# A change to a kernel

A Trainium2 kernel in Tile. Each change is traced through the code before it is run; then its result is given, and at the end why.

## The inputs

From the reference program:

~~~python
D_MODEL = 1024
BATCH = 1
SEQ = 1024
DEPTH = 1
HEAD_DIM = 64
BLOCK_Q = 128
N_SB_HEADS = 4
DIL_PATTERNS = ((128, 1), (512, 4), (2048, 16))
N_DIL_GROUPS = len(DIL_PATTERNS)
N_DIL_HEADS = 4
N_FOX_HEADS = 4
N_DIFF_HEADS = 4
DIFF_QK_DIM = HEAD_DIM // 2
N_BRANCH = 4
BRANCH_WIDTH = 4 * HEAD_DIM
D_FF = 4 * D_MODEL
RMS_EPS = 1e-6
N_ALIBI = N_DIL_GROUPS * N_DIL_HEADS + N_DIFF_HEADS
SB_W = N_SB_HEADS * HEAD_DIM
DIL_W = N_DIL_GROUPS * N_DIL_HEADS * HEAD_DIM
FOX_W = N_FOX_HEADS * HEAD_DIM
DIFF_QK_W = N_DIFF_HEADS * 2 * DIFF_QK_DIM
DIFF_V_W = N_DIFF_HEADS * HEAD_DIM
GATE_W = N_BRANCH * D_MODEL
SPLIT_SIZES = (SB_W,) * 3 + (DIL_W,) * 3 + (FOX_W,) * 3 + (N_FOX_HEADS,) + (DIFF_QK_W, DIFF_QK_W, DIFF_V_W) + (GATE_W,)
D_IN = sum(SPLIT_SIZES)
SPLIT_OFFSETS = tuple(sum(SPLIT_SIZES[:i + 1]) for i in range(len(SPLIT_SIZES) - 1))
kernel_name = 'hybrid_gated_four_mixer_decoder'
_drawn_inputs = setup_inputs
def setup_inputs(seed: int = 0) -> dict:
    key = jax.random.key(seed)
    ks = jax.random.split(key, 16)
    nrm = lambda k, shape, scale: jax.random.normal(k, shape, jnp.float32) * scale
    return {
        'x': nrm(ks[0], (BATCH, SEQ, D_MODEL), 1.0),
        'mix_norm_g': 1.0 + nrm(ks[1], (DEPTH, D_MODEL), 0.05),
        'w_in': nrm(ks[2], (DEPTH, D_MODEL, D_IN), D_MODEL ** -0.5),
        'b_forget': jax.random.uniform(ks[3], (DEPTH, N_FOX_HEADS), jnp.float32, 1.0, 4.0),
        'lambda_q1': nrm(ks[4], (DEPTH, DIFF_QK_DIM), 0.1),
        'lambda_k1': nrm(ks[5], (DEPTH, DIFF_QK_DIM), 0.1),
        'lambda_q2': nrm(ks[6], (DEPTH, DIFF_QK_DIM), 0.1),
        'lambda_k2': nrm(ks[7], (DEPTH, DIFF_QK_DIM), 0.1),
        'diff_norm_g': 1.0 + nrm(ks[8], (DEPTH, HEAD_DIM), 0.05),
        'w_branch': nrm(ks[9], (DEPTH, N_BRANCH, BRANCH_WIDTH, D_MODEL), BRANCH_WIDTH ** -0.5),
        'w_out': nrm(ks[10], (DEPTH, D_MODEL, D_MODEL), D_MODEL ** -0.5),
        'mlp_norm_g': 1.0 + nrm(ks[11], (DEPTH, D_MODEL), 0.05),
        'w_up': nrm(ks[12], (DEPTH, D_MODEL, D_FF), D_MODEL ** -0.5),
        'w_down': nrm(ks[13], (DEPTH, D_FF, D_MODEL), D_FF ** -0.5),
        'final_norm_g': 1.0 + nrm(ks[14], (D_MODEL,), 0.05),
    }
def setup_inputs(seed=0):
    import zlib
    import numpy as np
    out = dict(_drawn_inputs(seed))
    spreads = {}
    factors = {'lambda_k1': 3.351, 'lambda_q2': 6.506, 'lambda_k2': 6.227, 'diff_norm_g': 2.957}
    for name, (base, spread) in spreads.items():
        noise = np.random.default_rng([zlib.crc32(name.encode()), seed]).standard_normal(out[name].shape)
        drawn = base * np.exp(spread * noise) if base else spread * noise
        out[name] = __import__('jax').numpy.asarray(drawn.astype(out[name].dtype))
    for name, factor in factors.items():
        out[name] = (out[name] * factor).astype(out[name].dtype)
    return out
~~~

## The kernel

This version passes the check below. Parts that the changes do not touch are left out, as marked.

~~~python
# ... lines 1 to 6 stand in the diff
from concourse import mybir
from concourse.masks import make_identity
from concourse._compat import with_exitstack
F32 = mybir.dt.float32
F32R = mybir.dt.float32r
BF16 = mybir.dt.bfloat16
# ... lines 13 to 15 left out
AX = mybir.AxisListType
PSUM = bass.MemoryType.PSUM
# ... lines 18 to 26 stand in the diff
SB_Q, SB_K, SB_V = 0, 256, 512
DIL_Q, DIL_K, DIL_V = 768, 1536, 2304
FOX_Q, FOX_K, FOX_V = 3072, 3328, 3584
DIF_Q, DIF_K, DIF_V = 3844, 4100, 4356
GATE = 4612
SLOPES = [float(np.float32(2.0 ** (-8.0 * j / 16))) for j in range(1, 17)]
# ... lines 33 to 47 stand in the diff
def kernel_body(
    ctx: ExitStack,
# ... lines 50 to 52 left out
    w_in: bass.AP,
# ... lines 54 to 66 left out
    dbg=None,
):
# ... lines 69 to 71 left out
    w_in, w_out, w_up, w_down, w_branch = w_in[0], w_out[0], w_up[0], w_down[0], w_branch[0]
    dram = ctx.enter_context(tc.tile_pool(name="dram", bufs=1, space=DRAM))
    const = ctx.enter_context(tc.tile_pool(name="const", bufs=1))
    wp = ctx.enter_context(tc.tile_pool(name="wp", bufs=1))
    small = ctx.enter_context(tc.tile_pool(name="small", bufs=1))
# ... lines 77 to 89 left out
    def nm(s):
        uid[0] += 1
        return f"{s}_{uid[0]}"
    def wpiece(src, shape, eng=None):
        n = int(np.prod(shape))
        raw = wp.tile([P, 520], F32, tag="wr", bufs=NWR, name=nm("wr"))[:, :n]
        hi = wp.tile([P, 520], F32R, tag="wh", bufs=NWH, name=nm("wh"))[:, :n]
        lo = wp.tile([P, 520], F32R, tag="wl", bufs=NWH, name=nm("wl"))[:, :n]
# ... lines 98 to 111 left out
    def wcols(w, off, n, eng=None):
        kk = 512 // n if n <= 256 else 2
        kk = max(1, kk)
        res = []
        for j in range(NK // kk):
            src = w[j * kk * P:(j + 1) * kk * P, off:off + n].rearrange("(k p) c -> p k c", p=P)
            hi, lo = wpiece(src, (kk, n), eng)
            res += [(hi[:, i], lo[:, i]) for i in range(kk)]
        return res
    def mm3(ps, pairs):
        n = len(pairs)
        for i, ((ah, al), (bh, bl)) in enumerate(pairs):
            nc.tensor.matmul(ps, ah, bh, start=(i == 0), stop=False, skip_group_check=True)
            nc.tensor.matmul(ps, ah, bl, start=False, stop=False, skip_group_check=True)
            nc.tensor.matmul(ps, al, bh, start=False, stop=(i == n - 1), skip_group_check=True)
    def evac_hi(o, i, scale=1.0):
        nc.scalar.activation(o, i, AF.Copy, scale=scale)
    def evac_lo(o, i, hi, scale=1.0):
        if scale == 1.0:
            nc.vector.tensor_sub(o, i, hi.bitcast(F32))
        else:
            nc.vector.scalar_tensor_tensor(o, i, scale, hi.bitcast(F32), op0=ALU.mult, op1=ALU.subtract)
    def rstd_of(ss, n):
        nc.vector.tensor_scalar(ss, ss, 1.0 / n, EPS, op0=ALU.mult, op1=ALU.add)
        rs = small.tile([P, 1], F32, tag="rs", bufs=4, name=nm("rs"))
        with tc.high_priority(offset=EVAC_LEAD):
            nc.gpsimd.tensor_tensor(rs, ss, half_neg, op=ALU.pow)
        return rs
    def rms_rstd(xt, sq, n):
# ... lines 141 to 147 stand in the diff
        for b in range(2):
# ... lines 149 to 156 stand in the diff
    yd_d = [dram.tile([P, T], F32, name=f"yd_{p}") for p in range(2)]
# ... lines 158 to 170 stand in the diff
        ps_t = actx.enter_context(tc.tile_pool(name="ps_t", bufs=2, space=PSUM))
        ps_o = actx.enter_context(tc.tile_pool(name="ps_o", bufs=1, space=PSUM))
        ap_ = actx.enter_context(tc.tile_pool(name="att", bufs=1, reuse_waits="tile"))
        g_bc = ap_.tile([P, D], F32, tag="s", bufs=NS, name="g_bc")
        for t in range(NT):
            xt = ap_.tile([P, D], F32, tag="qk", bufs=NQK, name=nm("xt"))
            nc.sync.dma_start(xt, x[t * P:(t + 1) * P, :])
# ... lines 178 to 186 stand in the diff
                                compare_op=ALU.is_ge, fill=-BIG)
        mask_fox = const.tile([P, P], BF16, name="mask_fox")
        nc.gpsimd.memset(mask_fox, 0.0)
        nc.gpsimd.affine_select(mask_fox, mask_fox, pattern=[[-1, P]], base=0, channel_multiplier=1,
                                compare_op=ALU.is_ge, fill=BIG)
        ones_blk_f = wp.tile([P, P], F32, tag="wr", bufs=NWR, name="ones_blk_f")
# ... lines 193 to 204 left out
        lam_in = wp.tile([P, 520], F32, tag="wr", bufs=NWR, name="lam_in")[:, :128].rearrange("p (a b) -> p a b", a=4)
# ... lines 206 to 237 left out
        def qk_tile(n):
            return ap_.tile([P, T], F32R, tag="qk", bufs=NQK, name=nm(n))
        plan, held = [], []
        def w_next(off, n):
            assert plan[0] == (off, n), (plan[0], off, n)
            plan.pop(0)
            return held.pop() if held else wcols(w_in, off, n)
        def w_prefetch():
            if plan and not held:
                held.append(wcols(w_in, *plan[0]))
        def lin_T(off, evac):
# ... lines 249 to 330 stand in the diff
            return small.tile([P, w], F32, tag="st", bufs=24, name=nm(n))
        def qk_mm(ps, q, k, kl, qs, ks, stop=True):
            nc.tensor.matmul(ps, q[:, qs], k[:, ks], start=True, stop=False, skip_group_check=True)
            nc.tensor.matmul(ps, q[:, qs], kl[:, ks], start=False, stop=stop, skip_group_check=True)
# ... lines 335 to 379 left out
        def causal_pv(o_ps, vt, h, qt, ps_):
            c0 = (qt % 2) * 256
            gr = []
            for kb in range(2 * qt + 2):
                v = vt[:, kb, h]
                bl = [p[:, kb * P:(kb + 1) * P] for p in ps_]
                if kb == 2 * qt + 1:
                    gr.append((v, c0 + P, bl[1:], False, True))
                else:
                    gr.append((v, c0, bl, kb == 0, False))
# ... lines 390 to 412 stand in the diff
                for th in range(2):
                    o_ps = ps_o.tile([P, 512], F32, tag="o", name=nm("o"))
                    for qt in (2 * th, 2 * th + 1):
                        rows = []
                        for i in (2 * qt, 2 * qt + 1):
                            w = (i + 1) * P
                            sg, kp = s_tile("sg"), s_tile("kp")
# ... lines 420 to 464 left out
            cq = small.tile([P, 4, NT], F32, name="cq")
# ... lines 466 to 502 left out
        def proj_diff(pr):
            res = []
            for off, scale, pat in ((DIF_Q + pr * P, -(32 ** -0.5), (0, 1, 0, 1)), (DIF_K + pr * P, 1.0, (0, 0, 1, 1))):
                st_ = ap_.tile([P, 2, T], F32R, tag="v", bufs=3, name=nm("dst"))
                st = (st_[:, 0], st_[:, 1])
                def ev(th, ps):
                    sl = slice(th * 512, th * 512 + 512)
                    evac_hi(st[0][:, sl], ps, scale)
                    evac_lo(st[1][:, sl], ps, st[0][:, sl], scale)
# ... lines 512 to 518 stand in the diff
                        nc.scalar.dma_start(ms[m][32 * j:32 * j + 32].bitcast(F32),
                                          st[pat[j]][32 * m:32 * m + 32].bitcast(F32))
                res.append(ms)
            return res
        def attend_diff(pr, qs, ks, vt):
# ... lines 524 to 560 left out
        def diff_norm(pr, th):
# ... lines 562 to 570 left out
            def later():
# ... lines 572 to 577 left out
                nc.scalar.activation(r0, r0, AF.Exp, scale=-0.5)
                nc.vector.tensor_mul(m, m, r0)
                nc.vector.tensor_mul(m, m, r0)
                nc.vector.tensor_scalar(m, m, -0.5, 1.5, op0=ALU.mult, op1=ALU.add)
                nc.vector.tensor_mul(m, m, r0)
# ... lines 583 to 593 stand in the diff
                nc.vector.tensor_scalar_mul(bias, dist_c if g == 2 else dist_w, slope)
                for th in range(2):
                    o_ps = ps_o.tile([P, 512], F32, tag="o", name=nm("o"))
                    for qt in (2 * th, 2 * th + 1):
                        s2 = s_tile("s")
                        c0 = (qt % 2) * 256
                        bl = []
                        for j in range(2):
# ... lines 602 to 604 left out
                            else:
                                n = 256
# ... lines 607 to 613 stand in the diff
                            nc.scalar.activation(s, s, AF.Exp, scale=-1.0, bias=mn, accum_out=l)
                            bl.append([s[:, c * P:(c + 1) * P] for c in range(n // P)])
                        i = 2 * qt
                        if g == 2:
                            gr = [(vt[:, i, h], c0, bl[0], True, True), (vt[:, i + 1, h], c0 + P, bl[1], True, True)]
# ... lines 619 to 626 left out
        def dil_stats(g, mnl):
            ps = ps_t.tile([P, 512], F32, tag="t", name=nm("stp"))
            nc.tensor.transpose(ps[:64, :P], mnl.rearrange("p a h b -> p (a h b)"), ident)
            sb = small.tile([64, P], F32, tag="stt", bufs=2, name=nm("stt"))
            nc.scalar.copy(sb, ps[:64, :P])
            nc.scalar.dma_start(st_d[g].rearrange("a h (b p) -> (a h b) p", p=P), sb)
        def dil_weights():
# ... lines 634 to 651 left out
            for g in range(3):
                nc.vector.tensor_sub(mns[g], mns[g], mall)
                nc.scalar.activation(mns[g], mns[g], AF.Exp, scale=-1.0)
                nc.vector.tensor_mul(ls[g], ls[g], mns[g])
            nc.vector.tensor_add(ls[0], ls[0], ls[1])
            nc.vector.tensor_add(ls[0], ls[0], ls[2])
            nc.vector.reciprocal(ls[1], ls[0])
# ... lines 659 to 671 stand in the diff
                            nc.sync.dma_start(w[64 * h:64 * h + 64],
                                              dw_d[g, 2 * p + h:2 * p + h + 1, sl].to_broadcast([64, 512]))
                        nc.vector.tensor_mul(o, o, w)
                        if acc is None:
                            acc = o
# ... lines 677 to 764 stand in the diff
    gm_c = ctx.enter_context(ExitStack())
    gm = gm_c.enter_context(tc.tile_pool(name="gm", bufs=1, reuse_waits="tile"))
    sums_x1 = [gm.tile([P, NK * 512], F32, name=f"mg_{th}") for th in range(2)]
    merged = [[s[:, dm * 512:(dm + 1) * 512] for s in sums_x1] for dm in range(NK)]
    with tc.tile_pool(name="gate", bufs=1, reuse_waits="tile") as gp:
# ... lines 770 to 773 left out
        def split_y(n):
            ys = []
            for p in range(2):
                hi = gp.tile([P, T], F32R, tag="ysp", bufs=6, name=nm("yh"))
                lo = gp.tile([P, T], F32R, tag="ysp", bufs=6, name=nm("yl"))
                for th in range(2):
                    sl = slice(th * 512, th * 512 + 512)
                    yr = load_y(n, p, th)
                    nc.scalar.copy(hi[:, sl], yr)
                    nc.vector.tensor_sub(lo[:, sl], yr, hi[:, sl].bitcast(F32))
# ... lines 784 to 801 stand in the diff
            dp = dm - dm % 2
            return wpiece(w_branch[n, :, dp * P:(dp + 2) * P].rearrange("(k p) c -> p k c", p=P), (2, 256))
        def branch(n, dm, th, w, ys, sg):
            sl = slice(th * 512, th * 512 + 512)
# ... lines 806 to 814 left out
            if n != ORDER_N[-1]:
                add(m, m, sg)
            else:
                add(sg, m, sg)
                nc.scalar.copy(mh[th][:, dm], sg)
# ... lines 820 to 825 stand in the diff
                hT_pool_c.close()
                mp = m_ctx.enter_context(tc.tile_pool(name="mp", bufs=1, reuse_waits="tile", side="right"))
                m_ = {(s, th): mp.tile([P, NK, 512], F32R, name=f"m{s}_{th}")
                      for s, th in (("l", 1), ("h", 1), ("h", 0), ("l", 0))}
                mh, ml = ([m_[s, th] for th in range(2)] for s in "hl")
            if i % NK == 0:
                ys = split_y(n)
            if dm % 2 == 0:
                w = w_br(n, dm)
            sgs = nxt
            if i + 1 < len(seq):
# ... lines 837 to 842 stand in the diff
        def load_x1(th):
            for b in (2 * th, 2 * th + 1):
                nc.sync.dma_start(x1[b], x[2 * b * P:2 * (b + 1) * P, :].rearrange("(t p) d -> p t d", p=P))
        def out_proj(b, c, ws):
            cs = slice(c * 256, c * 256 + 256)
            ps = psA.tile([P, 2, 256], F32, tag="a", name=nm("po"))
            for j in range(2):
                th, tk = divmod(2 * b + j, 4)
                ts_ = slice(tk * P, (tk + 1) * P)
# ... lines 852 to 859 left out
        for c in range(3):
            for b in range(2):
                for dm in [left.pop(0) for _ in range(min(len(left), 1 if b else 2))]:
                    if dm % 2 == 0:
                        w = w_br(n, dm)
                    branch(n, dm, 1, w, ys, sgs[dm])
                if b == 0:
                    ws = wcols(w_out, c * 256, 256, nc.vector)
# ... lines 868 to 875 stand in the diff
                ("a22", "t4"))
    x1_d = [dram.tile([P, D], F32, name=f"x1_{t}") for t in range(NT)]
# ... lines 878 to 880 left out
    rwp = rw_c.enter_context(tc.tile_pool(name="rwp", bufs=1, reuse_waits="tile", side="right"))
    tb = {i: [h2a.tile([P, NH, H], F32R, name=f"{i}{s}") for s in "hl"] for i in ("b11", "b21", "b22")}
# ... lines 883 to 893 left out
        xt = x1[t // 2][:, t % 2]
# ... lines 895 to 897 left out
        rs = rstd_of(ss, D)
        xn = rwp.tile([P, D], F32, tag="xn", bufs=1, name=nm("xn"))
        nc.vector.scalar_tensor_tensor(xn, xt, rs, g2_bc, op0=ALU.mult, op1=ALU.mult)
        pss = []
# ... lines 902 to 913 left out
            t1, t2 = (rwp.tile([P, NH, P], F32, tag=i, bufs=2, name=nm(i)) for i in ("t1", "t2"))
# ... lines 915 to 922 left out
        res = {}
        for n, k0, c0 in (("a11", 0, 0), ("a12", NH, 0), ("a22", NH, P), ("a21", 0, P)):
            src = w_up[k0 * P:(k0 + NH) * P, j * 256 + c0:j * 256 + c0 + P].rearrange("(k p) c -> p k c", p=P)
            if j == 1:
                q = wp.tile([P, 520], F32, tag="wr", bufs=NWR, name=nm("wr"))[:, :H]
# ... lines 928 to 935 left out
        o = [wp.tile([P, 520], F32R, tag=s, bufs=NWH, name=nm(s))[:, :H] for s in ("wh", "wl")]
# ... lines 937 to 939 left out
    slots = [[s[:, i * H:(i + 1) * H] for i in range(8)] for s in sums_x1]
# ... lines 941 to 947 left out
        pss = {}
# ... lines 949 to 968 left out
            nc.gpsimd.tensor_add(s1, q["a21"], q["a22"])
            nc.gpsimd.tensor_sub(s2, s1, q["a11"])
            nc.gpsimd.tensor_sub(q["a21"], q["a11"], q["a21"])
        def p1():
            t_["u"] = ctile("u")
            nc.scalar.copy(t_["u"], prod(0, "x", False))
        def p6():
            nc.vector.tensor_add(t_["u"], prod(1, "y", True), t_["u"])
        def p2():
            t_["r11"] = ctile("r11")
            square(t_["r11"], prod(2, "x", True))
            nc.gpsimd.tensor_sub(q["a12"], q["a12"], s2)
# ... lines 981 to 986 left out
        def p3():
            t_["r12"] = ctile("r12")
            nc.vector.tensor_add(t_["r12"], prod(5, "z", True), t_["u"])
            square(t_["r12"], t_["r12"])
# ... lines 991 to 1008 left out
        ws = wcols(w_out, c * 256, 256, eng)
# ... lines 1010 to 1031 left out
    for p_ in ab:
        p_["end"]()
    for j in range(2, NPAIR):
        q2 = load_pair(j + 1) if j + 1 < NPAIR else None
# ... lines 1036 to 1050 left out
            o = wp.tile([P, 520], F32, tag="wr", bufs=NWR, name=nm("br"))[:, :H]
# ... lines 1052 to 1080 left out
        a_, b_ = PRODUCTS[n]
# ... lines 1082 to 1120 left out
        rs = rstd_of(ss, D)
# ... lines 1122 to 1137 left out
    for t, ps in down(0, "x", False):
        nc.scalar.copy(us[t], ps)
    for t, ps in down(5, "z", True):
        add(t, 1, ps)
    for t, ps in down(2, "x", True):
# ... lines 1143 to 1146 left out
    for t, ps in down(4, "w", False):
        add(t + NH, 1, ps)
        early(t, 0)
    for t, ps in down(1, "y", False):
        nc.vector.tensor_add(us[t], ps, us[t])
        nc.gpsimd.tensor_add(x2[t + NH][:, lo_], x2[t + NH][:, lo_], us[t])
    for t, ps in down(3, "y", True):
# ... lines 1154 to 1157 left out
    for t, ps in down(6, "w", True, APART):
# ... lines 1159 to 1163 left out
def kernel(**inputs):
# ... lines 1165 to 1171 left out
    for name in _INS:
        a = _np.ascontiguousarray(inputs[name])
        arrays[f"in_{name}_dram"] = a
        args.append(nc.dram_tensor(f"in_{name}_dram", a.shape, _mybir.dt.from_np(a.dtype), kind="ExternalInput").ap())
    for i, (shape, dtype) in enumerate(_OUTS):
        dt = _mybir.dt.from_np(_np.dtype(dtype))
        args.append(nc.dram_tensor(f"out_{i}_dram", shape, dt, kind="ExternalOutput").ap())
# ... lines 1179 to 1183 left out
~~~

## The check

Each version is built for the chip and then run in the instruction-level simulator with its race detector on. The run must end, and the outputs must be finite and agree with the reference within bounds. A version can fail by a data race, a semaphore race, a deadlock, NaN or inf, wrong values, a read of memory that it has not written, or a refusal by the build. The simulator fills memory that was never written with NaN and refuses most reads of bytes that still belong to an earlier tile. Tile gives a tile its slot at its first write; tiles of one tag take their slots in the order in which the code first writes them, while other ready work may be reordered; a deadlock over slots is found when the kernel is built. The race detector takes semaphore waits and drains, with what follows from them, as order. Queue order serves between TensorE's matmuls and transposes, except in the row-tile case below; on another engine it does not order a compute instruction's write after an earlier compute instruction's read, whatever the distance. It also counts as data races, when nothing orders them, two engines on one PSUM bank and 32-partition quadrant, reads included; two matmuls from different row tiles of one tiling mode into one bank and quadrant; and two Pool instructions in which different Q7 cores both read or both write the same 16 partitions, the cores being counted from each operand's start partition. A wait on an engine's compute instruction covers its earlier compute instructions. Most reads of SBUF or PSUM bytes last written under another tensor's name are refused, padding included.

## Change 1, to the kernel above

~~~diff
--- before.py
+++ after.py
@@ -1,6 +1,6 @@
 import math
 from contextlib import ExitStack
-from itertools import cycle
+from itertools import chain, cycle
 import numpy as np
 import concourse.bass as bass
 import concourse.tile as tile
@@ -18,9 +18,11 @@
 DRAM = bass.MemoryType.DRAM
 P = 128
 T = 1024
+H = 512
 D = 1024
 NT = T // P
 NK = D // P
+NH = NK // 2
 DFF = 4096
 EPS = 1e-6
 BIG = 1e30
@@ -33,15 +35,16 @@
 DIL_SLOPES = (SLOPES[0:4], SLOPES[8:12], SLOPES[12:16])
 DIF_SLOPES = SLOPES[4:8]
 DILATION = (1, 4, 8)
-N_BEFORE = (1, 4, 3, 3, 0, 0, 0, 0, 0, 1, 1, 0)
-N_AFTER = (0, 1, 1, 0, 0, 0, 0, 0, 1, 0, 3, 6)
+N_BEFORE = (0, 2, 2, 1, 3, 2)
+N_AFTER = (0, 1, 0, 0, 0, 0)
 N_MID = (0, 4)
+N_PROD = (16, 11, 11, 11, 11, 12, 12)
+N_TAIL = 16
+NU_DIL = 6
 EVAC_LEAD = 1000
 W_AT = 2
-DW_AT = 2
 NORM_AT = 2
-UORDER = (0, 1, 2, 3, 4, 5)
-ORDER_N = (3, 2, 1, 0)
+ORDER_N = (3, 2, 0, 1)
 NWR, NWH, NS, NPT, NQK = 4, 4, 5, 6, 12
 LAM_INIT = 0.8 - 0.6 * math.exp(0.0)
 @with_exitstack
@@ -141,7 +144,7 @@
         ss = small.tile([P, 1], F32, tag="ss", bufs=4, name=nm("ss"))
         nc.scalar.activation(sq, xt, AF.Square, accum_out=ss)
         return rstd_of(ss, n)
-    def norm_transpose(xt, rs, g_bc, t, hi, lo, xn, pspool, tag):
+    def norm_transpose(xt, rs, g_bc, t, xn, pspool, tag):
         if rs is None:
             rs = rms_rstd(xt, xn, D)
         nc.vector.scalar_tensor_tensor(xn, xt, rs, g_bc, op0=ALU.mult, op1=ALU.mult)
@@ -149,8 +152,7 @@
             ps = pspool.tile([P, 4, P], F32, tag=tag, name=nm("nt"))
             for i in range(4):
                 nc.tensor.transpose(ps[:, i], xn[:, (4 * b + i) * P:(4 * b + i + 1) * P], ident)
-            oh = hi[:, 4 * b:4 * b + 4, t * P:(t + 1) * P]
-            ol = lo[:, 4 * b:4 * b + 4, t * P:(t + 1) * P]
+            oh, ol = (q[:, :, t % 4 * P:(t % 4 + 1) * P] for q in hq[b, t // 4])
             nc.scalar.copy(oh, ps)
             nc.vector.tensor_sub(ol, ps, oh.bitcast(F32))
     ys_d = [[dram.tile([P, T], F32, name=f"ys_{n}_{p}") for p in range(2)] for n in range(4)]
@@ -158,13 +160,127 @@
     dil_d = [[dram.tile([P, T], F32, name=f"dil_{g}_{p}") for p in range(2)] for g in range(3)]
     st_d = [dram.tile([2, 4, T], F32, name=f"st_{g}") for g in range(3)]
     dw_d = dram.tile([3, 4, T], F32, name="dw")
-    gl_d = {}
     cum_d = dram.tile([4, T], F32, name="cum")
     hT_pool = tc.tile_pool(name="hT", bufs=1, side="right")
     hT_pool_c = ctx.enter_context(ExitStack())
     hTp = hT_pool_c.enter_context(hT_pool)
-    hTh = hTp.tile([P, NK, T], F32R, name="hTh")
-    hTl = hTp.tile([P, NK, T], F32R, name="hTl")
+    hq = {(kh, th): [hTp.tile([P, NH, H], F32R, name=f"hT{s}_{kh}{th}") for s in "hl"]
+          for kh in range(2) for th in range(2)}
+    def hT(k, a, n):
+        return tuple(q[:, k % NH, a % H:a % H + n] for q in hq[k // NH, a // H])
+    t_d = {i: [dram.tile([P, NH, H], F32, name=f"{i}{s}_d") for s in "hl"] for i in ("t1", "t2", "t3", "t4")}
+    GPAIRS = [(n, d) for n in ORDER_N for d in range(NK // 2)]
+    gl_d = {(n, dm): dram.tile([P, T], F32, name=f"gl_{n}_{dm}") for n in ORDER_N for dm in range(NK)}
+    gu_d = {p: dram.tile([P, H], F32, name=nm("gu")) for p in GPAIRS}
+    ge_d = {p: dram.tile([P, H], F32, name=nm("ge")) for p in GPAIRS}
+    QUARTERS = (("a11", 0, 0), ("a12", NH, 0), ("a22", NH, P), ("a21", 0, P))
+    def gate_w(p, names, slot):
+        res = {}
+        for n, k0, c0 in QUARTERS:
+            if n in names:
+                c = GATE + p[0] * D + 2 * p[1] * P + c0
+                res[n] = slot()
+                nc.sync.dma_start(res[n].rearrange("p (a b) -> p a b", a=NH),
+                                  w_in[k0 * P:(k0 + NH) * P, c:c + P].rearrange("(k p) c -> p k c", p=P))
+        return res
+    def wsplit2(i):
+        hi, lo = (wp.tile([P, 520], F32R, tag=s, bufs=NWH, name=nm(s))[:, :H] for s in ("wh", "wl"))
+        nc.gpsimd.tensor_scalar(hi, i, 1.0, 1.0, op0=ALU.mult, op1=ALU.mult)
+        nc.vector.tensor_sub(lo, i, hi.bitcast(F32))
+        return hi, lo
+    def gate_mm(ps, w, b, start=True, stop=True):
+        wh, wl = wsplit2(w)
+        bh, bl = b
+        for k in range(NH):
+            w_, v_ = wh[:, k * P:(k + 1) * P], wl[:, k * P:(k + 1) * P]
+            nc.tensor.matmul(ps, w_, bh[:, k], start=start and k == 0, stop=False, skip_group_check=True)
+            nc.tensor.matmul(ps, w_, bl[:, k], start=False, stop=False, skip_group_check=True)
+            nc.tensor.matmul(ps, v_, bh[:, k], start=False, stop=stop and k == NH - 1, skip_group_check=True)
+    def gate_out(p, c, i):
+        nc.scalar.dma_start(gl_d[p[0], 2 * p[1] + c[0]][:, c[1] * H:(c[1] + 1) * H], i)
+    def wr_slot():
+        return wp.tile([P, 520], F32, tag="wr", bufs=NWR, name=nm("wr"))[:, :H]
+    def load_t(i, place):
+        for s in range(2):
+            nc.sync.dma_start(hq[place][s].bitcast(F32), t_d[i][s])
+    def gate_sums_a(q):
+        nc.gpsimd.tensor_add(q["a21"], q["a21"], q["a22"])
+        nc.gpsimd.tensor_sub(q["a21"], q["a21"], q["a11"])
+        nc.gpsimd.tensor_sub(q["a22"], q["a12"], q["a21"])
+    def gate_sums_b(q):
+        nc.gpsimd.tensor_sub(q["a11"], q["a11"], q["a21"])
+        nc.gpsimd.tensor_add(q["a21"], q["a21"], q["a22"])
+    def gate_a(pairs, slots, bank, out):
+        q = {0: gate_w(pairs[0], ("a11", "a12", "a21", "a22"), slots[0])}
+        st = {}
+        def p1(i):
+            gate_sums_a(q[i])
+            st[i] = dict(ps=bank(), u=out())
+            gate_mm(st[i]["ps"], q[i]["a11"], hq[0, 0], stop=False)
+            with tc.high_priority(offset=EVAC_LEAD):
+                nc.scalar.copy(st[i]["u"], st[i]["ps"])
+        def p2(i):
+            c = out()
+            gate_mm(st[i]["ps"], q[i]["a12"], hq[1, 0], start=False)
+            with tc.high_priority(offset=EVAC_LEAD):
+                nc.scalar.copy(c, st[i]["ps"])
+            gate_out(pairs[i], (0, 0), c)
+        def p6(i):
+            ps, u = bank(), st[i]["u"]
+            gate_mm(ps, q[i]["a21"], hq[0, 1])
+            with tc.high_priority(offset=EVAC_LEAD):
+                nc.vector.tensor_add(u, ps, u)
+            nc.scalar.dma_start(gu_d[pairs[i]], u)
+        def p3(i):
+            ps, e = bank(), out()
+            gate_mm(ps, q[i]["a22"], hq[1, 1])
+            with tc.high_priority(offset=EVAC_LEAD):
+                nc.vector.tensor_add(e, ps, st[i]["u"])
+            nc.scalar.dma_start(ge_d[pairs[i]], e)
+        n = len(pairs)
+        for i in range(n):
+            if i + 1 < n:
+                q[i + 1] = gate_w(pairs[i + 1], ("a11", "a12", "a21", "a22"), slots[(i + 1) % 2])
+            if i < n - 2:
+                for f in (p1, p2, p6, p3):
+                    f(i)
+                    yield
+            elif i == n - 1:
+                for f, t in ((p1, ("t3", (0, 0))), (p2, ("t1", (1, 0))), (p6, ("t4", (0, 1))), (p3, None)):
+                    for j in (n - 2, n - 1):
+                        f(j)
+                        if t and j == n - 1:
+                            load_t(*t)
+                        yield
+    def gate_b(pairs, slots, bank, out):
+        names = ("a11", "a22", "a21")
+        q = gate_w(pairs[0], names, slots[0])
+        for i, p in enumerate(pairs):
+            u, e, c = out(), out(), out()
+            nc.sync.dma_start(u, gu_d[p])
+            nc.sync.dma_start(e, ge_d[p])
+            gate_sums_b(q)
+            q2 = gate_w(pairs[i + 1], names, slots[(i + 1) % 2]) if i + 1 < len(pairs) else None
+            ps = bank()
+            gate_mm(ps, q["a11"], hq[0, 0])
+            with tc.high_priority(offset=EVAC_LEAD):
+                nc.vector.tensor_add(u, ps, u)
+            yield
+            ps = bank()
+            gate_mm(ps, q["a21"], hq[1, 0])
+            with tc.high_priority(offset=EVAC_LEAD):
+                nc.vector.tensor_add(c, ps, u)
+                nc.vector.tensor_add(e, ps, e)
+            gate_out(p, (1, 1), c)
+            gate_out(p, (0, 1), e)
+            yield
+            ps = bank()
+            gate_mm(ps, q["a22"], hq[0, 1])
+            with tc.high_priority(offset=EVAC_LEAD):
+                nc.vector.tensor_add(u, ps, u)
+            gate_out(p, (1, 0), u)
+            q = q2
+            yield
     with ExitStack() as actx:
         ps_lin = actx.enter_context(tc.tile_pool(name="ps_lin", bufs=3, space=PSUM))
         ps_sc = actx.enter_context(tc.tile_pool(name="ps_sc", bufs=2, space=PSUM))
@@ -178,9 +294,9 @@
             if t == 0:
                 nc.sync.dma_start(g_bc, mix_norm_g[0:1, :].to_broadcast([P, D]))
             if t == W_AT:
-                ws_first = [wcols(w_in, (DIF_V, DIL_V, DIL_V + 256, DIL_V + 512, FOX_V, SB_V)[UORDER[0]], 256)]
+                ws_first = [wcols(w_in, DIF_V, 256)]
             xn = ap_.tile([P, D], F32, tag="s", bufs=NS, name=nm("xn"))
-            norm_transpose(xt, None, g_bc, t, hTh, hTl, xn, ps_t, "t")
+            norm_transpose(xt, None, g_bc, t, xn, ps_t, "t")
         mask_sb = const.tile([P, P], BF16, name="mask_sb")
         nc.gpsimd.memset(mask_sb, 0.0)
         nc.gpsimd.affine_select(mask_sb, mask_sb, pattern=[[-1, P]], base=-1, channel_multiplier=1,
@@ -249,82 +365,128 @@
             ws = w_next(off, P)
             for th in range(2):
                 ps = ps_lin.tile([P, 512], F32, tag="lin", name=nm("lin"))
-                sl = slice(th * 512, th * 512 + 512)
-                mm3(ps, [(ws[k], (hTh[:, k, sl], hTl[:, k, sl])) for k in range(NK)])
+                mm3(ps, [(ws[k], hT(k, th * H, H)) for k in range(NK)])
                 with tc.high_priority(offset=EVAC_LEAD):
                     evac(th, ps)
-        def order(ap, th, dil):
-            if dil == 1:
-                return ap[:, th * 512:(th + 1) * 512]
-            n = 512 // dil
-            return ap.rearrange("p (r n) -> p r n", r=dil)[:, :, th * n:(th + 1) * n]
-        def src(ap, dil):
-            if dil == 1:
-                return ap
-            return ap.rearrange("p (n r) -> p r n", r=dil)
-        def proj_pair(qoff, koff, scale, dil):
+        def proj_pair(qoff, koff, scale):
             qA, qB = qk_tile("qA"), qk_tile("qB")
             def ev_q(th, ps):
+                sl = slice(th * H, th * H + H)
                 for h, q in ((0, qA), (1, qB)):
                     r = slice(64 * h, 64 * h + 64)
                     r2 = slice(64 - 64 * h, 128 - 64 * h)
-                    hi = order(q[r], th, dil)
-                    evac_hi(hi, src(ps[r], dil), scale)
-                    evac_lo(order(q[r2], th, dil), src(ps[r], dil), hi, scale)
+                    evac_hi(q[r, sl], ps[r], scale)
+                    evac_lo(q[r2, sl], ps[r], q[r, sl], scale)
             lin_T(qoff, ev_q)
             kA, kB, kl = qk_tile("kA"), qk_tile("kB"), (qk_tile("klA"), qk_tile("klB"))
             for h in range(2):
                 nc.gpsimd.memset(kl[h][64 - 64 * h:128 - 64 * h].bitcast(F32), 0.0)
             def ev_k(th, ps):
+                sl = slice(th * H, th * H + H)
                 for h, k in ((0, kA), (1, kB)):
                     r = slice(64 * h, 64 * h + 64)
-                    hi = order(k[r], th, dil)
-                    evac_hi(hi, src(ps[r], dil))
-                    evac_lo(order(kl[h][r], th, dil), src(ps[r], dil), hi)
+                    evac_hi(k[r, sl], ps[r])
+                    evac_lo(kl[h][r, sl], ps[r], k[r, sl])
             lin_T(koff, ev_k)
             nc.scalar.dma_start(kA[64:128].bitcast(F32), kA[0:64].bitcast(F32))
             nc.scalar.dma_start(kB[0:64].bitcast(F32), kB[64:128].bitcast(F32))
             return (qA, qB), (kA, kB), kl
-        def proj_v(voff, dil, fl=None):
+        def proj_v(voff, fl=None, v_d=None):
             n = 260 if fl is not None else 256
             ws = w_next(voff, n)
-            vt = [ap_.tile([P, NT, 2, P], F32R, tag="v", bufs=3, name=nm("v")) for _ in range(2)]
-            v_d = [dram.tile([T, 4 * 64], F32, name=nm("v_d")) for _ in range(2)] if dil > 1 else None
+            if v_d is None:
+                vt = [ap_.tile([P, NT, 2, P], F32R, tag="v", bufs=3, name=nm("v")) for _ in range(2)]
             per = 1 if fl is not None else 2
             for b0 in range(0, NT, per):
                 ps = ps_lin.tile([P, 512], F32, tag="lin", name=nm("linv"))
                 for j in range(per):
-                    ts_ = slice((b0 + j) * P, (b0 + j + 1) * P)
-                    pairs = [((hTh[:, k, ts_], hTl[:, k, ts_]), ws[k]) for k in range(NK)]
+                    pairs = [(hT(k, (b0 + j) * P, P), ws[k]) for k in range(NK)]
                     if fl is not None:
                         mm3(ps[:, :n], pairs)
                     else:
                         mm3(ps.rearrange("p (a b c) -> p a b c", a=2, b=2)[:, :, j], pairs)
-                if dil > 1:
+                if v_d is not None:
                     vs = s_tile("vs")[:, :T].bitcast(F32R).rearrange("p (a b d) -> p a b d", a=2, d=P)
                 with tc.high_priority(offset=EVAC_LEAD):
                     for p in range(2):
                         i = ps[:, p * per * P:(p + 1) * per * P].rearrange("p (a d) -> p a d", d=64)
-                        if dil > 1:
+                        if v_d is not None:
                             o = vs[:, p]
                         else:
                             o = vt[p].rearrange("p b h d -> p (b h) d")[:, 2 * b0:2 * (b0 + per)]
                         evac_hi(o[:, :, 0:64], i)
                         evac_lo(o[:, :, 64:128], i, o[:, :, 0:64])
-                        if dil > 1:
+                        if v_d is not None:
                             nc.scalar.dma_start(
                                 v_d[p][b0 * P:(b0 + per) * P, :].rearrange("(b p) c -> p b c", p=P),
                                 o.rearrange("p (b h) d -> p b (h d)", b=per).bitcast(F32))
                     if fl is not None:
                         nc.vector.tensor_add(fl[:, :, b0], ps[:, 256:260], bf_row)
-            if dil > 1:
-                m = T // dil // P
-                for p in range(2):
-                    for r in range(dil):
-                        nc.sync.dma_start(
-                            vt[p][:, r * m:(r + 1) * m].rearrange("p b h d -> p b (h d)").bitcast(F32),
-                            v_d[p].rearrange("(b p r) c -> r p b c", r=dil, p=P)[r])
-            return vt
+            return vt if v_d is None else None
+        qk_d = {(w, g, pr): dram.tile([P, T], F32, name=f"{w}d_{g}_{pr}")
+                for w in "qk" for g in range(3) for pr in range(2)}
+        v_d = [[dram.tile([T, 4 * 64], F32, name=f"vd_{g}_{p}") for p in range(2)] for g in range(3)]
+        def ahead_proj(w, g, pr):
+            if w == "v":
+                proj_v(DIL_V + g * 256, v_d=v_d[g])
+                w_prefetch()
+                return
+            ws = w_next(w_cols(w, g, pr)[0], P)
+            pss = []
+            for th in range(2):
+                ps = ps_lin.tile([P, 512], F32, tag="lin", name=nm("lin"))
+                mm3(ps, [(ws[k], hT(k, th * H, H)) for k in range(NK)])
+                pss.append(ps)
+            w_prefetch()
+            for th in range(2):
+                o = wp.tile([P, 520], F32, tag="wr", bufs=NWR, name=nm("gs"))[:, :H]
+                with tc.high_priority(offset=EVAC_LEAD):
+                    nc.scalar.copy(o, pss[th])
+                nc.scalar.dma_start(qk_d[w, g, pr][:, th * H:th * H + H], o)
+        def w_cols(w, g, pr):
+            if w == "v":
+                return DIL_V + g * 256, 256
+            return (DIL_Q if w == "q" else DIL_K) + g * 256 + pr * P, P
+        ahead = [(w, g, pr) for g in range(3) for w, pr in (("v", 0), ("q", 0), ("k", 0), ("q", 1), ("k", 1))]
+        def load_v(vt, g, p):
+            dil = DILATION[g]
+            m = T // dil // P
+            for r in range(dil):
+                nc.sync.dma_start(vt[:, r * m:(r + 1) * m].rearrange("p b h d -> p b (h d)").bitcast(F32),
+                                  v_d[g][p].rearrange("(b p r) c -> r p b c", r=dil, p=P)[r])
+        def head_ops(o, land, g, pr, h):
+            dil = DILATION[g]
+            def cls(ap):
+                return ap if dil == 1 else ap.rearrange("p (r n) -> p r n", r=dil)
+            def src(ap):
+                return ap if dil == 1 else ap.rearrange("p (n r) -> p r n", r=dil)
+            q, k, kl = o
+            a, b = slice(0, 64), slice(64, 128)
+            for w, r in (("q", a), ("k", b)):
+                nc.sync.dma_start(land[r], qk_d[w, g, pr][64 * h:64 * h + 64])
+            evac_hi(cls(q[a]), src(land[a]), -0.125)
+            evac_lo(cls(q[b]), src(land[a]), cls(q[a]), -0.125)
+            evac_hi(cls(k[b]), src(land[b]))
+            evac_lo(cls(kl[a]), src(land[b]), cls(k[b]))
+            nc.scalar.dma_start(k[a].bitcast(F32), k[b].bitcast(F32))
+        def make_t():
+            for k in range(NH):
+                x1_, x2_ = s_tile("tx"), s_tile("tx")
+                x11, x12, x21, x22 = x1_[:, 0:H], x1_[:, H:T], x2_[:, 0:H], x2_[:, H:T]
+                for o, (kh, th) in ((x11, (0, 0)), (x12, (0, 1)), (x21, (1, 0)), (x22, (1, 1))):
+                    hi, lo = hq[kh, th]
+                    nc.gpsimd.tensor_add(o, hi[:, k].bitcast(F32), lo[:, k].bitcast(F32))
+                nc.vector.tensor_sub(x11, x12, x11)
+                nc.vector.tensor_sub(x12, x22, x12)
+                nc.vector.tensor_sub(x22, x22, x11)
+                nc.vector.tensor_sub(x21, x21, x22)
+                for i, o in (("t1", x11), ("t2", x22), ("t3", x12), ("t4", x21)):
+                    sp = ap_.tile([P, T + 8], F32R, tag="s", bufs=NS, name=nm("tsp"))
+                    hi, lo = sp[:, 0:H], sp[:, H:T]
+                    nc.scalar.copy(hi, o)
+                    nc.vector.tensor_sub(lo, o, hi.bitcast(F32))
+                    for s, part_ in enumerate((hi, lo)):
+                        nc.scalar.dma_start(t_d[i][s][:, k], part_.bitcast(F32))
         def s_tile(n):
             return ap_.tile([P, T + 8], F32, tag="s", bufs=NS, name=nm(n))
         def stat(n, w=1):
@@ -390,23 +552,6 @@
             pv(o_ps, gr)
         def y_tile():
             return ap_.tile([P, T], F32, tag="y", bufs=1, name=nm("y"))
-        def gate_ahead(n, dm):
-            gl_d[n, dm] = dram.tile([P, T], F32, name=f"gl_{n}_{dm}")
-            ws = w_next(GATE + n * D + dm * P, P)
-            pss = []
-            for th in range(2):
-                sl = slice(th * 512, th * 512 + 512)
-                ps = ps_lin.tile([P, 512], F32, tag="lin", name=nm("lg"))
-                mm3(ps, [(ws[k], (hTh[:, k, sl], hTl[:, k, sl])) for k in range(NK)])
-                pss.append(ps)
-            w_prefetch()
-            for th in range(2):
-                g = wp.tile([P, 520], F32, tag="wr", bufs=NWR, name=nm("gs"))[:, :512]
-                with tc.high_priority(offset=EVAC_LEAD):
-                    nc.scalar.copy(g, pss[th])
-                nc.scalar.dma_start(gl_d[n, dm][:, th * 512:th * 512 + 512], g)
-        ahead = [(n, dm) for dm in (0, 2, 4, 6, 1, 3, 5, 7) for n in ORDER_N[1:]]
-        ahead += [(ORDER_N[0], dm) for dm in range(NK - 1, 2, -1)]
         def attend_sb(pr, q, k, kl, vt):
             y = y_tile()
             for h in range(2):
@@ -512,7 +657,7 @@
                 lin_T(off, ev)
                 if scale == 1.0:
                     for _ in range(N_MID[pr]):
-                        gate_ahead(*ahead.pop(0))
+                        ahead_proj(*ahead.pop(0))
                 ms = [qk_tile("dm") for _ in range(4)]
                 for m in range(4):
                     for j in range(4):
@@ -583,11 +728,12 @@
                 nc.vector.scalar_tensor_tensor(y, y, dg_col, m, op0=ALU.mult, op1=ALU.mult)
                 nc.scalar.dma_start(ys_d[3][pr][:, sl], y)
             return later
-        def attend_dil(g, pr, q, k, kl, vt, mnl):
+        def attend_dil(g, pr, ops, vt, mnl):
             dil = DILATION[g]
             y = y_tile()
             for h in range(2):
                 hh = 2 * pr + h
+                q, k, kl = ops(h)
                 slope = DIL_SLOPES[g][hh] * dil
                 wd = P if g == 2 else 256
                 bias = ap_.tile([P, 256], F32, tag="dbias", bufs=2, name=nm("db"))[:, :wd]
@@ -607,7 +753,7 @@
                             k0 = (i + 1) * P - n
                             s = s2[:, j * 256:j * 256 + n]
                             ps = ps_sc.tile([P, 512], F32, tag="sc", name=nm("sc"))[:, :n]
-                            qk_mm(ps, q[h], k[h], kl[h], slice(i * P, i * P + P), slice(k0, k0 + n))
+                            qk_mm(ps, q, k, kl, slice(i * P, i * P + P), slice(k0, k0 + n))
                             mn, l = mnl[:, 0, hh, i:i + 1], mnl[:, 1, hh, i:i + 1]
                             nc.vector.tensor_tensor_reduce(s, ps, bias[:, wd - n:wd], 1.0, 3e38,
                                                            op0=ALU.add, op1=ALU.min, accum_out=mn)
@@ -659,13 +805,14 @@
             for g in range(3):
                 nc.vector.tensor_mul(mns[g], mns[g], ls[1])
                 nc.scalar.dma_start(dw_d[g].rearrange("h (b p) -> (h b) p", p=P), mns[g])
-        def dil_combine():
+        def dil_combine(tiles):
+            tiles = cycle(tiles)
             for p in range(2):
                 for th in range(2):
                     sl = slice(th * 512, th * 512 + 512)
                     acc = None
                     for g in range(3):
-                        ow = ap_.tile([P, T], F32, tag="qk", bufs=NQK, name=nm("dow"))
+                        ow = next(tiles)
                         o, w = ow[:, 0:512], ow[:, 512:1024]
                         nc.sync.dma_start(o, dil_d[g][p][:, sl])
                         for h in range(2):
@@ -677,88 +824,106 @@
                         else:
                             nc.vector.tensor_add(acc, acc, o)
                     nc.scalar.dma_start(ys_d[1][p][:, sl], acc)
-        units = []
         state = {}
         def unit_diff(pr):
-            def p_():
-                if pr == 0:
-                    state["v"] = proj_v(DIF_V, 1)
-                v = state["v"]
-                qs, ks = proj_diff(pr)
-                return lambda: attend_diff(pr, qs, ks, v[pr])
-            return p_
-        def unit_dil(g, pr):
-            def p_():
-                if pr == 0:
-                    state["v"] = proj_v(DIL_V + g * 256, DILATION[g])
-                    state["mnl"] = small.tile([P, 2, 4, NT], F32, tag="mnl", bufs=2, name=nm("mnl"))
-                v, mnl = state["v"], state["mnl"]
-                q, k, kl = proj_pair(DIL_Q + g * 256 + pr * P, DIL_K + g * 256 + pr * P, -0.125, DILATION[g])
-                def a_():
-                    attend_dil(g, pr, q, k, kl, v[pr], mnl)
-                    if pr == 1:
-                        dil_stats(g, mnl)
-                return a_
-            return p_
+            if pr == 0:
+                state["v"] = proj_v(DIF_V)
+            v = state["v"]
+            qs, ks = proj_diff(pr)
+            return lambda: attend_diff(pr, qs, ks, v[pr])
         def unit_fox(pr):
-            def p_():
-                if pr == 0:
-                    fl = small.tile([P, 4, NT], F32, name="fl")
-                    state["v"] = proj_v(FOX_V, 1, fl)
-                    state["cq"] = fox_cum(fl)
-                v, cq = state["v"], state["cq"]
-                q, k, kl = proj_pair(FOX_Q + pr * P, FOX_K + pr * P, -0.125, 1)
-                return lambda: attend_fox(pr, q, k, kl, v[pr], cq)
-            return p_
+            if pr == 0:
+                fl = small.tile([P, 4, NT], F32, name="fl")
+                state["v"] = proj_v(FOX_V, fl)
+                state["cq"] = fox_cum(fl)
+            v, cq = state["v"], state["cq"]
+            q, k, kl = proj_pair(FOX_Q + pr * P, FOX_K + pr * P, -0.125)
+            return lambda: attend_fox(pr, q, k, kl, v[pr], cq)
         def unit_sb(pr):
-            def p_():
-                if pr == 0:
-                    state["v"] = proj_v(SB_V, 1)
-                v = state["v"]
-                q, k, kl = proj_pair(SB_Q + pr * P, SB_K + pr * P, 0.125, 1)
-                return lambda: attend_sb(pr, q, k, kl, v[pr])
-            return p_
-        gs = [unit_diff] + [lambda pr, g=g: unit_dil(g, pr) for g in range(3)] + [unit_fox, unit_sb]
-        units = [gs[u](pr) for u in UORDER for pr in range(2)]
-        if dbg and "units" in dbg:
-            units = [u for i, u in enumerate(units) if i in dbg["units"]]
+            if pr == 0:
+                state["v"] = proj_v(SB_V)
+            v = state["v"]
+            q, k, kl = proj_pair(SB_Q + pr * P, SB_K + pr * P, 0.125)
+            return lambda: attend_sb(pr, q, k, kl, v[pr])
+        units = [(u, pr) for u in (unit_diff, unit_fox, unit_sb) for pr in range(2)]
+        offs = ((DIF_V, DIF_Q, DIF_K), (FOX_V, FOX_Q, FOX_K), (SB_V, SB_Q, SB_K))
         ns = iter(list(ahead))
-        def plan_gates(n):
-            plan.extend((GATE + a * D + c * P, P) for a, c in (next(ns) for _ in range(n)))
-        offs = ((DIF_V, DIF_Q, DIF_K), (DIL_V, DIL_Q, DIL_K), (DIL_V + 256, DIL_Q + 256, DIL_K + 256),
-                (DIL_V + 512, DIL_Q + 512, DIL_K + 512), (FOX_V, FOX_Q, FOX_K), (SB_V, SB_Q, SB_K))
-        for i, (u, pr) in enumerate((u, pr) for u in UORDER for pr in range(2)):
+        def plan_ahead(n):
+            plan.extend(w_cols(*next(ns)) for _ in range(n))
+        for i in range(len(units)):
+            u, pr = divmod(i, 2)
             if i:
-                plan_gates(N_BEFORE[i - 1])
+                plan_ahead(N_BEFORE[i - 1])
             if pr == 0:
-                plan.append((offs[u][0], 260 if u == 4 else 256))
+                plan.append((offs[u][0], 260 if u == 1 else 256))
             plan.append((offs[u][1] + pr * P, P))
             plan.append((offs[u][2] + pr * P, P))
             if u == 0:
-                plan_gates(N_MID[pr])
+                plan_ahead(N_MID[pr])
             if i:
-                plan_gates(N_AFTER[i - 1])
-        plan_gates(N_BEFORE[-1] + N_AFTER[-1])
+                plan_ahead(N_AFTER[i - 1])
+        plan_ahead(N_BEFORE[-1] + N_AFTER[-1])
         held += ws_first
-        nxt = units[0]()
+        nxt = units[0][0](units[0][1])
+        make_t()
         for i in range(len(units)):
             nxt()
             for _ in range(N_BEFORE[i]):
-                gate_ahead(*ahead.pop(0))
+                ahead_proj(*ahead.pop(0))
             if i + 1 < len(units):
-                nxt = units[i + 1]()
-            if i == len(units) - 1:
-                dil_combine()
+                nxt = units[i + 1][0](units[i + 1][1])
             for _ in range(N_AFTER[i]):
-                gate_ahead(*ahead.pop(0))
+                ahead_proj(*ahead.pop(0))
             if NORM_AT < i <= NORM_AT + 4:
                 norm()
             if NORM_AT <= i < NORM_AT + 4:
                 norm = diff_norm(*divmod(i - NORM_AT, 2))
-            if i == max(len(units) - 1 - DW_AT, 2 * max(UORDER.index(g) for g in (1, 2, 3)) + 1):
-                dil_weights()
-    if dbg and dbg.get("stop") == "att":
-        return ys_d, dil_d, st_d, cum_d
+        assert not ahead and not plan
+        load_t("t2", (0, 1))
+        vts = [ap_.tile([P, NT, 2, P], F32R, tag="v", bufs=3, name=nm("v")) for _ in range(2)]
+        gw = ap_.tile([P, 4 * H], F32, tag="v", bufs=3, name="gw")
+        land = ap_.tile([P, T], F32, tag="qk", bufs=NQK, name="land")
+        sets = [[qk_tile(n) for n in ("q", "k", "kl")] for _ in range(3)]
+        go = [ap_.tile([P, T], F32, tag="qk", bufs=NQK, name=nm("go")) for _ in range(2)]
+        for s in sets:
+            nc.gpsimd.memset(s[2][64:128].bitcast(F32), 0.0)
+        gw_ = cycle([gw[:, i * H:(i + 1) * H] for i in range(4)])
+        go_ = cycle([t[:, i * H:(i + 1) * H] for t in go for i in range(2)])
+        slots = (wr_slot, lambda: next(gw_))
+        def bank():
+            return ps_lin.tile([P, 512], F32, tag="lin", name=nm("lg"))
+        heads = [(g, pr, h) for g in range(3) for pr in range(2) for h in range(2)]
+        ready = []
+        def head_next():
+            i = len(ready)
+            if i < len(heads):
+                if heads[i][2] == 0:
+                    load_v(vts[i // 2 % 2], *heads[i][:2])
+                head_ops(sets[i % 3], land, *heads[i])
+                ready.append(sets[i % 3])
+        fill = chain(gate_a(GPAIRS, slots, bank, lambda: next(go_)),
+                     gate_b(GPAIRS[:-NK // 2], slots, bank, lambda: next(go_)))
+        def products(n):
+            for _ in range(n):
+                next(fill, None)
+        head_next()
+        head_next()
+        products(N_PROD[0])
+        mnls = []
+        for i in range(NU_DIL):
+            g, pr = divmod(i, 2)
+            if pr == 0:
+                mnls.append(small.tile([P, 2, 4, NT], F32, tag="mnl", bufs=2, name=nm("mnl")))
+            def ops(h):
+                head_next()
+                return ready[2 * i + h]
+            attend_dil(g, pr, ops, vts[i % 2], mnls[g])
+            if pr == 1:
+                dil_stats(g, mnls[g])
+            products(N_PROD[i + 1])
+        dil_weights()
+        dil_combine([ap_.tile([P, T], F32, tag="qk", bufs=NQK, name=nm("dow")) for _ in range(10)])
+        products(1000)
     psA = ctx.enter_context(tc.tile_pool(name="psA", bufs=4, space=PSUM, reuse_waits="tile"))
     psB = ctx.enter_context(tc.tile_pool(name="psB", bufs=4, space=PSUM, reuse_waits="tile"))
     m_ctx = ctx.enter_context(ExitStack())
@@ -784,18 +949,11 @@
                 ys.append((hi, lo))
             return ys
         def gate(n, dm, ths):
-            ws = wcols(w_in, GATE + n * D + dm * P, P) if (n, dm) not in gl_d else None
             res = {}
             for th in ths:
-                sl = slice(th * 512, th * 512 + 512)
-                sg = gp.tile([P, 512], F32, tag="sg", bufs=16, name=nm("sg"))
-                if ws is None:
-                    nc.sync.dma_start(sg, gl_d[n, dm][:, sl])
-                    pg = sg
-                else:
-                    pg = psA.tile([P, 512], F32, tag="a", name=nm("pg"))
-                    mm3(pg, [(ws[k], (hTh[:, k, sl], hTl[:, k, sl])) for k in range(NK)])
-                nc.scalar.activation(sg, pg, AF.Sigmoid)
+                sg = gp.tile([P, 512], F32, tag="sg", bufs=14, name=nm("sg"))
+                nc.sync.dma_start(sg, gl_d[n, dm][:, th * 512:th * 512 + 512])
+                nc.scalar.activation(sg, sg, AF.Sigmoid)
                 res[th] = sg
             return res
         def w_br(n, dm):
@@ -820,6 +978,10 @@
                 nc.vector.tensor_sub(ml[th][:, dm], sg, mh[th][:, dm].bitcast(F32))
         seq = [(n, dm, (0, 1)) for n in ORDER_N[:-1] for dm in range(NK)]
         seq += [(ORDER_N[-1], dm, (0,)) for dm in range(NK)]
+        def gq():
+            return gp.tile([P, 512], F32, tag="gq", bufs=6, name=nm("gq"))
+        fill = gate_b(GPAIRS[-NK // 2:], (gq, gq), lambda: psA.tile([P, 512], F32, tag="a", name=nm("pg")),
+                      lambda: gp.tile([P, 512], F32, tag="go", bufs=4, name=nm("go")))
         nxt = gate(*seq[0])
         for i, (n, dm, ths) in enumerate(seq):
             if i == NK:
@@ -837,6 +999,8 @@
                 nxt = gate(*seq[i + 1])
             for th in ths:
                 branch(n, dm, th, w, ys, sgs[th])
+            for _ in range(2 if i < NK - 2 else 0):
+                next(fill, None)
         x1 = [sums_x1[b // 2][:, b % 2 * 2 * D:(b % 2 + 1) * 2 * D].rearrange("p (t d) -> p t d", t=2)
               for b in range(NT // 2)]
         ss4 = small.tile([P, NT, 4], F32, name="ss4")
@@ -868,8 +1032,6 @@
                 out_proj(b, c, ws)
         assert not left
         load_x1(1)
-    H = 512
-    NH = NK // 2
     NPAIR = DFF // 256
     APART = 3
     PRODUCTS = (("a11", "b11"), ("s2", "t2"), ("a12", "b21"), ("s1", "t1"), ("s3", "t3"), ("s4", "b22"),
~~~

### Trace

1. The diff, in order.
 - Constants: `H`, `NH`; `N_BEFORE`/`N_AFTER` shrink from 12 entries to 6; `N_PROD`, `NU_DIL`; `ORDER_N = (3, 2, 0, 1)`; `NORM_AT = 2` stays.
 - `norm_transpose` writes eight tiles `hq[kh, th]` instead of `hTh`/`hTl`.
 - New DRAM tiles `t_d`, `gu_d`, `ge_d`; gate products by seven-product block multiplication in `gate_a`/`gate_b`.
 - `proj_pair`/`proj_v` lose `dil`; the dilated projections go to `qk_d` and `v_d` through `ahead_proj`, and return through `load_v` and `head_ops`. `make_t` uses tag "s".
 - `attend_dil` takes an `ops` callback; `dil_combine` takes a list of tiles.
 - The unit loop now covers 6 units (diff, fox, sb, two each); the dilated units follow it.
 - Gate pool: "sg" 16 to 14, new "gq" (6) and "go" (4); a second `gate_b` runs there on psA.

2. `hq` indexing. `hq[b, t // 4]` with columns `t % 4 * P` gives, at t=0, quarter (b,0) columns 0..127; at t=5, (b,1) columns 128..255; at t=7, (b,1) columns 384..511. `hT(k, a, n)` reads `k % NH` of quarter `(k // NH, a // H)`: k=5, a=640 reads (1,1), row 1, column 128. Writer and reader agree.

3. Algebra. `make_t` gives x11 = B12-B11 = T1, x12 = B22-B12 = T3, x22 = B22-T1 = T2, x21 = B21-T2 = -T4. `gate_sums_a` gives a21 = A21+A22-A11 = S2 and a22 = A12-S2 = S4. C11 = A11·B11 + A12·B21; U2 = A11·B11 + S2·T2; e = U2 + S4·B22. In `gate_b`, a11 = S3 and a21 = S1: u = U2 + S3·T3, c = u + S1·T1 = C22, e + S1·T1 = C12, and u + A22·(-T4) = C21. Targets (1,1), (0,1) and (1,0) match. Is any quarter replaced too early? t2 goes to (0,1) after all projections; t3, t1 and t4 each load at j = n-1, after both pairs have used the old quarter. It closes.

4. PSUM partial sum. `gate_mm(..., stop=False)`, a ScalarE copy, then `start=False` into the same bank. The Trainium skill (PSUM) allows a synchronised read in the middle of a group, and Tile tracks the tile, so the copy precedes the later write. Other groups clear bits only in their own banks; at most three of the "lin" banks are live (pairs 14 and 15, plus the p6 bank once p2 is done).

5. Rings. `go_` has four halves. A middle pair takes u, c, e = 0, 1, 2. For the last two: u14 = 0, u15 = 1, c14 = 2, c15 = 3, e14 = 0, e15 = 1, so e14 falls on u14; `tensor_add(e, ps, u)` is then in place on identical addresses, and the earlier `gu_d` DMA is tracked. Weights: even pairs take four wr slots, odd pairs the four quarters of `gw`; pair 2 loads while pair 1 is computed, after pair 0 is spent. In the gate pool, 3+3 "gq" tiles fill 6. The w_br piece stays live over wh slots 1, 2 of the products and is read at dm=1 before the fourth product wants its slot.

6. Tag "qk": `land` 1 + `sets` 9 + `go` 2 = 12 = NQK. The ten "dow" tiles come after the last head, when `land` and `sets` are free, beside `go`: 12. Tag "v": two `vts` and `gw` = 3. In `make_t`, two x tiles plus rotating tsp tiles fit in 5 slots, since each tsp is freed by its own DMAs. No slot cycle appears.

7. Generator counts. `gate_a` yields 14·4 + 8 = 64; the first `gate_b` 12·3 = 36. `N_PROD` sums to 84 and `products(1000)` finishes the rest. The second `gate_b` yields 12, called 2·6 = 12 times for i = 0..5, before `hT_pool_c.close()` at i = NK. The n=1 gates are first read at i=23. Good.

8. Plan counts. N_BEFORE 10 + N_AFTER 1 + N_MID 4 = 15 = len(`ahead`). The plan appends N_BEFORE[i-1], v, q, k, N_MID, N_AFTER[i-1], the same order as the calls. `assert not ahead and not plan` holds.

9. Dilated operands. `head_ops` writes q both halves, k[b], kl[a], then k[a] by DMA; kl[b] is the `memset` on `s[2][64:128]`. For h=1, `land` rows come from `qk_d` rows 64..127 into partitions 0..63 and 64..127. Every byte of the three operands has a writer. `ops(h)` makes head 2i+h+2 ready ahead and returns set (2i+h) % 3; the third set differs from it. It closes.

10. The deferred norms. Does the shorter unit list still run each one? The lines: `if NORM_AT < i <= NORM_AT + 4: norm()`, then `if NORM_AT <= i < NORM_AT + 4: norm = diff_norm(*divmod(i - NORM_AT, 2))`. With `len(units)` = 6, i runs 0..5:
 - i=2: norm = diff_norm(0,0)
 - i=3: runs (0,0); norm = (0,1)
 - i=4: runs (0,1); norm = (1,0)
 - i=5: runs (1,0); norm = diff_norm(1,1)
 - i=6, where (1,1) would run, does not exist. With the former 12 units it did.

11. Is (1,1) run elsewhere? The text from the end of this loop to `psA` is entirely in the diff: `load_t`, the tiles, `products`, `attend_dil`, `dil_weights`, `dil_combine`. None calls `norm`. The former code made all four calls in the loop, so the unseen unchanged lines had no cause to hold a fifth.

12. What does the missing call leave? Inside `later`, `nc.scalar.dma_start(ys_d[3][pr][:, sl], y)` writes the result. For pr=1, th=1 this is `ys_d[3][1][:, 512:1024]`, and no other printed line writes it. ORDER_N starts with 3, so `split_y(3)` at i=0 calls `load_y(3, 1, 1)` (body left out; the name and arguments point to this half). The tile is written in its th=0 half, so the build need not object. The simulator meets DRAM bytes never written, filled with NaN.

13. Weighing. The algebra, rings, slots and counts close. The dropped fourth norm is certain on every schedule and is met at the first split of branch 3. The forecast is a read of never-written memory; the NaN it carries would be its consequence.

Verdict before the run: it reads memory that it has not written, or goes out of bounds (chance of passing: 4 in 100).

### Result

The version produced NaN or inf.

~~~text
NonfiniteError: ys_3_1_88 has 65536 nan elements, 100%
~~~

## Trying a fix

Steps 10 to 12 found this fault: `ys_3_1` is `ys_d[3][1]`, and 65536 = 128 x 512 is its unwritten half. The message does not explain the 88. The repair must call the pending `norm` once after the loop.

~~~diff
--- before.py
+++ after.py
@@ -879,4 +879,5 @@
             if NORM_AT <= i < NORM_AT + 4:
                 norm = diff_norm(*divmod(i - NORM_AT, 2))
+        norm()
         assert not ahead and not plan
         load_t("t2", (0, 1))
~~~

After i = 5, `norm` holds the closure for (1, 1), so the call writes `ys_d[3][1][:, 512:1024]` before `split_y(3)` reads it. It precedes the new "v" and "qk" tiles; likely its pending tiles are released first and no tag gains a tile. The left-out bodies and the output stages, whose values the NaN could have hidden, are the remaining risk; since slots and gate algebra closed in the trace, passing is likely. Chance of passing: 88 in 100.

The patched version passed the check.

The run confirms that calling the pending `norm()` once after the loop cures the fault, and it showed no second one; the patched version was not run on a chip. "The repair must call the pending `norm` once after the loop" is too strong: `NORM_AT = 1` would also make four calls inside the loop. The forecast's "its pending tiles are released first and no tag gains a tile" guessed at left-out lines of `later`, and its second half is wrong: `later` adds a tile to tag "t" and one to tag "s". Given up is the one-unit gap before the fourth norm.

## Why change 1 failed

The code decides this case: every half of a buffer that is later read needs its producer to be called. A deferred call made in one trip and run in the next needs a further trip, or a call after the loop. The earlier kernel had the same two `if` lines with `NORM_AT = 2`, but 12 units, so i = 6 made the fourth call.

A chip would be harmed too: branch 3 would take whatever DRAM held there instead of its normalised output (not run).

The trace in hindsight. The cause was predicted correctly; the check reported it as NaN, which step 13 named, and not as a read of unwritten memory. Step 10 decided it by running the loop, and steps 11 and 12 located the half.

Step 5 is false in its slots: "u14 = 0, u15 = 1, c14 = 2, c15 = 3, e14 = 0, e15 = 1". Fourteen pairs take 42 halves and 42 mod 4 = 2, so the values are 2, 3, 0, 1, 2, 3. Likewise "A middle pair takes u, c, e = 0, 1, 2" holds only for pairs 0, 4, 8 and 12, since each pair starts three halves further round the ring. That e14 falls on u14 still holds.

Step 12 rested on the left-out `load_y`, and step 11 partly on unseen lines; the message and the pass of the patched version support both. That pass also settles the algebra, slot and plan doubts of steps 3 to 9 for the simulator.

To carry over. When a change shortens a loop that creates deferred calls in one trip and runs them in the next, run the last trips by hand and count calls made against calls run, then find who reads the output of any left over.
